# A change to a kernel

A Trainium2 kernel in raw Bass. Each change is traced through the code before it is run; then its result is given, and at the end why.

## The inputs

From the reference program:

~~~python
D_MODEL = 1024
BATCH = 1
SEQ = 256
DEPTH = 1
N_MIXERS = 2
ATT_HEADS = 8
ATT_HEAD_DIM = D_MODEL // ATT_HEADS
MOBA_BLOCK = 256
MOBA_TOPK = 3
MOBA_QUERY_CHUNK = 32
MLSTM_HEADS = 8
MLSTM_DV = D_MODEL // MLSTM_HEADS
MLSTM_DQK = MLSTM_DV // 2
MLSTM_CHUNK = 64
GATE_SOFTCAP = 15.0
D_FF = 4 * D_MODEL
RMS_EPS = 1e-6
N_ATTN_LAYERS = (DEPTH + N_MIXERS - 1) // N_MIXERS
N_MLSTM_LAYERS = DEPTH // N_MIXERS
DEPTH_2 = 2
N_A_LAYERS = DEPTH_2 // 2
N_B_LAYERS = DEPTH_2 - N_A_LAYERS
HGRN_EXPAND = 128
HGRN_HEADS = D_MODEL // HGRN_EXPAND
HGRN_DK = HGRN_EXPAND
HGRN_DV = D_MODEL // HGRN_HEADS
HGRN_D_KEY = HGRN_HEADS * HGRN_DK
HGRN_D_VAL = HGRN_HEADS * HGRN_DV
HGRN_CHUNK = 64
NSA_HEADS = 16
NSA_KV_HEADS = 4
NSA_GROUP = NSA_HEADS // NSA_KV_HEADS
NSA_HEAD_DIM = D_MODEL // NSA_HEADS
NSA_Q_WIDTH = NSA_HEADS * NSA_HEAD_DIM
N_BRANCH = 3
CMP_BLOCK = 32
CMP_STRIDE = 16
CMP_HIDDEN = 256
SEL_BLOCK = 64
N_SELECT = 16
WINDOW = 512
Q_BLOCK = 128
ROPE_THETA = 10000.0
def setup_inputs(seed=0):
    out = dict(first_inputs(seed))
    for name, value in second_inputs(seed + 1).items():
        if name != "x":
            out[name + "_2"] = value
    return out
def setup_inputs(seed=0):
    import zlib
    import numpy as np
    out = dict(_drawn_inputs(seed))
    spreads = {}
    factors = {'ada_b_2': 3.36,
     'norm_mix_2': 8.0,
     'norm_ffn_2': 8.0,
     'hgrn_out_norm_2': 8.0,
     'kv_ada_b_2': 8.0,
     'kv_norm_2': 28.311,
     'nsa_k_norm_2': 28.271,
     'cmp_pos_2': 34.426,
     'nsa_q_norm_2': 28.24}
    for name, (base, spread) in spreads.items():
        noise = np.random.default_rng([zlib.crc32(name.encode()), seed]).standard_normal(out[name].shape)
        drawn = base * np.exp(spread * noise) if base else spread * noise
        out[name] = __import__('jax').numpy.asarray(drawn.astype(out[name].dtype))
    for name, factor in factors.items():
        out[name] = (out[name] * factor).astype(out[name].dtype)
    return out
~~~

## The kernel

This version passes the check below. Parts that the changes do not touch are left out, as marked.

~~~python
from contextlib import ExitStack
import numpy as np
import concourse.bass as bass
from concourse import mybir
F32 = mybir.dt.float32
F32R = mybir.dt.float32r
BF16 = mybir.dt.bfloat16
ALU = mybir.AluOpType
ACT = mybir.ActivationFunctionType
AX = mybir.AxisListType.X
P = 128
T = 256
TT = T // P
D = 1024
# ... lines 15 to 17 left out
HH, DK = 8, 128
LEVELS = [64, 32, 16, 8, 4, 2, 1]
NL = len(LEVELS)
HIN_ORDER = (1, 0, 3, 2)
NH, NKV, NG, DN = 16, 4, 4, 64
FFN = -(-8 * D // (3 * 256)) * 256
CB, CS = 32, 16
NCMP = T // CS - CB // CS + 1
# ... lines 26 to 28 left out
N_QKV, N_ACC, N_FF1, N_HIN, N_FF2, N_KV, N_Q = 3, 1, FF1 // 512, 4, FFN // 256, 2, 1
# ... lines 30 to 32 left out
Q_HIN = Q_FF1 + N_FF1
Q_HOUT = Q_HIN + N_HIN
# ... lines 35 to 51 left out
A_HIN = A_FF1 + N_FF1 - 1
A_HOUT = A_HIN + N_HIN
# ... lines 54 to 58 left out
def constants():
    t = np.arange(P)
    ident = np.eye(P, dtype=np.float32)
    q, k = t[:, None], t[None, :]
# ... lines 63 to 76 stand in the diff
    ang = np.arange(T, dtype=np.float32)[:, None] * inv[None, :].astype(np.float32)
    rope = np.stack([np.cos(ang), np.sin(ang)], 1).astype(np.float32)
    rope = rope.reshape(TT, P, 2 * (DN // 2)).transpose(1, 0, 2).reshape(P, -1)
    tok = np.arange(T).reshape(TT, P).T
    seen = (np.arange(NCMP) * CS + CB - 1)[None, None, :] <= tok[:, :, None]
    cmask = np.stack([np.where(seen, 0.0, NEG), seen.astype(np.float64)], 1).reshape(P, -1)
    selv = np.zeros((P, 2, 8, 16), np.float32)
# ... lines 84 to 90 left out
    return {
        "k_small": f(np.concatenate([ident, rope, cmask, bm, selv.reshape(P, -1)], 1)),
        "k_dist": f(np.concatenate([dist, caus], 1)),
        "k_levels": f(np.concatenate([ml.reshape(P, -1), mask.reshape(P, -1)], 1)),
    }
SMALL = {}
_o = 0
for _n, _w in (("ident", P), ("rope", TT * DN), ("cmask", 2 * TT * NCMP), ("bm", 8), ("selv", 256)):
# ... lines 99 to 105 stand in the diff
            return ctx.enter_context(nc.sbuf_tensor(name, shape, dt))
        def sem(name):
            return ctx.enter_context(nc.semaphore(name))
        raw = sb("raw", [P, 4, 2048])
        whi = sb("whi", [P, 4, 2048], F32R)
        wlo = sb("wlo", [P, 4, 2048], F32R)
        adaw = sb("adaw", [P, 2, 2048])
        adaacc = sb("adaacc", [P, 512])
# ... lines 114 to 118 left out
        gain_b = sb("gain_b", [P, D])
# ... lines 120 to 130 left out
        mhalf = stat[:, 4:36]
        onb = sb("onb", [P, DK])
        zrow = sb("zrow", [1, 512], BF16)
# ... lines 134 to 137 left out
        psum = ctx.enter_context(nc.psum_tensor("psum", [P, 8, 512], F32))
# ... lines 139 to 141 left out
        ident = cst("ident")
        def area(lo, *shape):
            n = int(np.prod(shape))
            v = arena[:, lo:lo + n]
            if len(shape) == 1:
                return v
            names = "abcde"[:len(shape)]
            return v.rearrange(f"p ({' '.join(names)}) -> p {' '.join(names)}", **{k: s for k, s in zip(names, shape)})
# ... lines 150 to 163 left out
        sq = area(1024, 4, T)
        sil = area(2048, TT, T)
        gat = area(2560, TT, T)
        hin = area(0, 4, TT, D)
# ... lines 168 to 182 stand in the diff
        hs = area(16512, 64)
        hsq = gain_b[:, 512:512 + 2 * DK].rearrange("p (i d) -> p i d", i=TT)
        kv = area(0, TT, 6, NKV, DN)
        nq = area(3072, TT, NH, DN)
        nqT = area(5120, 8, T)
        nkT = area(7168, 2, NKV, T)
        nqrT = area(9216, 8, T)
# ... lines 190 to 211 left out
        raw_full = [sem(f"raw_full{s}") for s in range(4)]
        hi_ready = [sem(f"hi_ready{s}") for s in range(4)]
        lo_ready = [sem(f"lo_ready{s}") for s in range(4)]
        used = [sem(f"used{s}") for s in range(4)]
        ada_full = [sem(f"ada_full{s}") for s in range(2)]
        ada_used = [sem(f"ada_used{s}") for s in range(2)]
        ada_step, ada_turned, ada_saved = sem("ada_step"), sem("ada_turned"), sem("ada_saved")
        consts_in, x_in, vec_in = sem("consts_in"), [sem(f"x_in{i}") for i in range(TT)], sem("vec_in")
        vec_turned, vec_saved, c_ready, ones_set = sem("vec_turned"), sem("vec_saved"), sem("c_ready"), sem("ones_set")
        gain_in = sem("gain_in")
        n_sq, n_rstd, n_y, n_turned, n_affine, n_hi, n_x = [sem("n_" + s) for s in ("sq", "rstd", "y", "turned", "affine", "hi", "x")]
        aff_ready = sem("aff_ready")
        p_sq, p_rstd, p_res = [sem("p_" + s) for s in ("sq", "rstd", "res")]
        evac_a, evac_d = sem("evac_a"), sem("evac_d")
        acc_done = sem("acc_done")
        act_done, gate_done, h_turned, h_sq, h_hi, h_lo = [sem(s) for s in ("act_done", "gate_done", "h_turned", "h_sq", "h_hi", "h_lo")]
        bg_turned, bg_saved = sem("bg_turned"), sem("bg_saved")
        a_qk, a_qks, a_s, a_m, a_e, a_pt, a_pts, a_o, a_os = [sem("a_" + s) for s in ("qk", "qks", "s", "m", "e", "pt", "pts", "o", "os")]
# ... lines 230 to 239 stand in the diff
        k_ = {n: sem("k_" + n) for n in ("even", "evens", "wgh", "wgl", "flat", "hid", "hidst", "hidT", "hids", "kc", "kcs", "sq", "rs", "kcd", "kct", "kcts",
                                         "vb", "vbs", "krope", "kT", "kTs", "g", "gs", "qsq", "qn", "qT", "qTs", "qr", "qrT", "qrTs",
                                         "cs", "cm", "ce", "cp", "cT", "cTs", "co", "cos")}
        w_s, w_m, w_e, w_pt, w_pts, w_o, w_os = [sem("w_" + s) for s in ("s", "m", "e", "pt", "pts", "o", "os")]
        out_done = sem("out_done")
        def wait(eng, s, v):
            if not isinstance(v, int) or v > 0:
                eng.wait_ge(s, v)
# ... lines 248 to 256 left out
        def _(sp):
            def free_slot(s, n):
                if isinstance(n, int) and n == Q_CMP + 1:
                    sp.wait_ge(used[s], n)
                elif not isinstance(n, int) or n > 0:
                    wait(sp, hi_ready[s], n)
                    wait(sp, lo_ready[s], n)
            def wide(w, s, n, nb, width=512):
# ... lines 265 to 267 left out
                sp.dma_start(dst, v[:, :, bass.ds(nb * width, width)]).then_inc(raw_full[s], 32)
            def deep(w, s, n, g, kt=2):
# ... lines 270 to 272 left out
                sp.dma_start(dst, v[:, bass.ds(g * kt, kt), :]).then_inc(raw_full[s], 32)
            def gated(w, s, n, fb):
# ... lines 275 to 277 left out
                sp.dma_start(dst[:, :, 0:256], v[:, :, bass.ds(fb * 256, 256)]).then_inc(raw_full[s], 16)
                sp.dma_start(dst[:, :, 256:512], v[:, :, bass.ds(fb * 256 + FFN, 256)]).then_inc(raw_full[s], 16)
            def ada(w, half, m, nb):
                if not isinstance(m, int) or m > 0:
                    sp.wait_ge(ada_used[half], m)
# ... lines 283 to 346 left out
            def mlp2(layer, q0, t, ada_a=None, last=False):
                up2, dn2 = a["ffn_w_in_2"][layer], a["ffn_w_out_2"][layer]
                if not last:
                    gated(up2, 0, t + q0 + 1, t + 1)
# ... lines 351 to 353 left out
                if not last:
                    gated(up2, 1, t + q0 + 1, t + 1)
                deep(dn2, 2, t + q0, 2 * t, kt=1)
# ... lines 357 to 363 stand in the diff
            f2a = A_F2A - 1
            for t in (1, 2):
                mlp2(0, Q_F2A, t, (a["ada_w_2"][2], t + f2a, t + f2a - M_L2))
            with sp.Fori(M_KV - f2a, M_L3 - f2a) as t:
                mlp2(0, Q_F2A, t, (a["kv_ada_w_2"], t + f2a, t - (M_KV - f2a)))
            with sp.Fori(M_L3 - f2a, N_FF2 - 1) as t:
# ... lines 370 to 397 left out
            for i in range(TT):
                sp.wait_ge(p_res, 11 + i)
                sp.dma_start(out[0].rearrange("(i p) d -> p i d", p=P)[:, i, :], res[:, i, :]).then_inc(out_done, 16)
            sp.wait_ge(out_done, 32)
        @block.gpsimd
        def _(pool):
            gp = nc.gpsimd
            chain = Chain(pool, poolc)
# ... lines 406 to 409 left out
            def rsqrt(src, dst, tmp, n, mean, done):
                chain(gp.tensor_scalar(tmp, src, mean, EPS, ALU.mult, ALU.add))
                gp.tensor_tensor(dst, tmp, n, ALU.pow).then_inc(done, 1)
            def norm(j):
                for i in range(TT):
                    pool.wait_ge(n_sq, 2 * j + i + 1)
                    rsqrt(ss[:, i:i + 1], rstd[:, i:i + 1], stat[:, 40 + i:41 + i], mhalf[:, 0:1], 1.0 / D, n_rstd)
            def post(k):
# ... lines 418 to 423 stand in the diff
            post(0)
            pool.wait_ge(p_res, 2)
            gp.dma_start(gain_b[:], a["norm_ffn_post"][0].partition_broadcast(P)).then_inc(gain_in, 16)
            norm(1)
            post(1)
# ... lines 429 to 434 stand in the diff
                h, i = n // 2, n % 2
                if i == 0:
# ... lines 437 to 450 stand in the diff
            pool.wait_ge(n_turned, 20)
            with nc.allow_non_contiguous_dma(reason="small operands"):
                gp.dma_start(knb[:, 0:3, :], a["nsa_k_norm_2"].rearrange("j d -> (j d)").partition_broadcast(P)
                             .rearrange("p (j d) -> p j d", d=DN)).then_inc(knb_in, 16)
                gp.dma_start(knb[:, 3, :], a["nsa_q_norm_2"][0].partition_broadcast(P)).then_inc(knb_in, 16)
                gp.dma_start(wgs, a["nsa_w_q_2"][0].rearrange("(k p) n -> p k n", p=P)[:, :, D:D + 48]).then_inc(nsa_in, 16)
                gp.dma_start(w2s, a["cmp_w2_2"].rearrange("j (h p) d -> p j h d", p=P)).then_inc(nsa_in, 16)
# ... lines 458 to 465 left out
        def _(act):
            sc = nc.scalar
            chain = Chain(act, actc)
            def split(s, n, width=2048):
                act.wait_ge(raw_full[s], 32 * n + 32)
                if not isinstance(n, int) or n > 0:
                    act.wait_ge(used[s], n)
                sc.copy(whi[:, s, 0:width], raw[:, s, 0:width]).then_inc(hi_ready[s], 1)
            def norm(k, j):
                for i in range(TT):
                    act.wait_ge(p_res, 2 * (j - 1) + i + 1)
                    sc.activation(y[:, i, :], res[:, i, :], ACT.Square, accum_out=ss[:, i:i + 1]).then_inc(n_sq, 1)
                norm_high(k)
            def norm_high(k):
                for b in range(4):
                    act.wait_ge(n_affine, 4 * k + b + 1)
                    sc.copy(xhi[:, 2 * b:2 * b + 2, :], xf[:, 2 * b:2 * b + 2, :]).then_inc(n_hi, 1)
            def post(k):
                for i in range(TT):
                    if i == 0:
                        act.wait_ge(acc_done, k + 1)
                    else:
                        act.wait_ge(used[3], ACC_END[k] + 1)
                    sc.activation(y[:, i, :], psum[:, 2 * i:2 * i + 2, :].rearrange("p b n -> p (b n)"), ACT.Square,
                                  accum_out=stat[:, 36 + i:37 + i]).then_inc(p_sq, 1)
            def turn(k):
                for b in range(4):
                    act.wait_ge(t_turned, 4 * k + b + 1)
                    sc.copy(xhi[:, 2 * b:2 * b + 2, :], psum[:, 4 + b, :].rearrange("p (k t) -> p k t", k=2)).then_inc(t_hi, 1)
# ... lines 495 to 545 left out
            def mlp1(t, first=False):
                split(0, t + (Q_FF1 + 1))
                act.wait_ge(used[1], t + (Q_FF1 + 1))
# ... lines 549 to 553 left out
                for b in range(2):
# ... lines 555 to 558 left out
                    sc.copy(hhi[:, 2 * b:2 * b + 2, :], sq[:, 2 * b:2 * b + 2, :]).then_inc(h_hi, 1)
# ... lines 560 to 569 left out
            def act_of(t):
                sec = HIN_ORDER[t]
                act.wait_ge(evac_d, G_HIN + 2 * t + 2)
                act.wait_ge(evac_a, G_HIN + 2 * t + 2)
                x = hin[:, sec, :, :]
                if sec == 1:
                    chain(sc.activation(tmp, x, ACT.Abs))
                    chain(sc.activation(tmp, tmp, ACT.Exp, scale=-1.0))
                    chain(sc.activation(tmp, tmp, ACT.Ln, bias=1.0))
                    sc.activation(hk, x, ACT.Sigmoid, scale=-1.0).then_inc(g_f, 1)
# ... lines 580 to 597 stand in the diff
            for b in range(4):
                sc.copy(ghi[:, :, b * 256:(b + 1) * 256], hin[:, 1, :, b * 256:(b + 1) * 256]).then_inc(g_hi, 1)
            def qk_save(h):
                act.wait_ge(r_qk, h + 1)
                if h >= 2:
                    act.wait_ge(r_s, 2 * h - 2)
                sc.copy(qkTh[h % 2].rearrange("p j t -> p (j t)"), psum[:, 0, :]).then_inc(r_qks, 1)
            def exps(n):
                act.wait_ge(r_e, n + 1)
                if n >= 2:
                    act.wait_ge(r_z, n - 1)
                    act.wait_ge(r_k, n - 1)
                    if n % 2 == 0:
                        act.wait_ge(r_k7, n // 2)
                b = 1 + 2 * (n % 2)
                sc.activation(ee[n % 2], psum[:, b:b + 2, :].rearrange("p b (l t) -> p (b l) t", t=P), ACT.Exp).then_inc(r_ee, 1)
            def out_save(h):
                act.wait_ge(r_o, h + 1)
                wait(act, r_ms, h)
                for i in range(TT):
                    ins = sc.activation(hsq[:, i, :], psum[:, 7, (1 + i) * P:(2 + i) * P], ACT.Square,
                                        accum_out=hs[:, 8 * i + h:8 * i + h + 1])
                ins.then_inc(r_ms, 1)
                sc.copy(hin[:, 0, :, h * DK:(h + 1) * DK],
                        psum[:, 7, P:3 * P].rearrange("p (i d) -> p i d", i=2)).then_inc(r_os, 1)
# ... lines 623 to 635 stand in the diff
            split(1, Q_F2A)
            norm(3, 3)
            split(2, Q_F2A, 1024)
            split(3, Q_F2A, 1024)
            def mlp2(t, q0, hb, first=False, nxt=2048, last=False):
                if not last:
                    split(0, t + (q0 + 1), nxt)
                act.wait_ge(used[1], t + (q0 + 1))
# ... lines 644 to 650 left out
                sc.copy(hhi[:, 0:2, :], psum[:, 6, :].rearrange("p (k t) -> p k t", k=2)).then_inc(h_hi, 1)
# ... lines 652 to 669 left out
            act.wait_ge(used[3], Q_NQ)
# ... lines 671 to 674 left out
            sc.copy(kt2.rearrange("p j h m -> p j (h m)"), psum[:, 5:7, :]).then_inc(k_["evens"], 1)
            act.wait_ge(nsa_in, 32)
            sc.copy(wgh, wgs.rearrange("p k n -> p (k n)")).then_inc(k_["wgh"], 1)
# ... lines 678 to 704 left out
            for i in range(TT):
                last = sc.activation(pc[:, i, :, 0:NCMP], pc[:, i, :, 0:NCMP], ACT.Exp)
# ... lines 707 to 733 left out
        def _(v):
            ve = nc.vector
            chain = Chain(v, dve)
            def split(s, n, width=2048):
                v.wait_ge(hi_ready[s], n + 1)
                ve.tensor_tensor(wlo[:, s, 0:width], raw[:, s, 0:width], whi[:, s, 0:width].bitcast(F32),
                                 ALU.subtract).then_inc(lo_ready[s], 1)
# ... lines 741 to 756 left out
            def ada_save(m, bank=7):
                v.wait_ge(ada_turned, m + 1)
                ve.tensor_copy(adacol[:, bass.ds(m * 4, 4)], psum[:, bank, 0:4]).then_inc(ada_saved, 1)
            def mods(key, gain, upto, n=24):
                c = LCOL[key]
                v.wait_ge(ada_saved, upto)
                v.wait_ge(vec_saved, 2)
                ve.tensor_tensor(adacol[:, c:c + n], adacol[:, c:c + n], bcol[:, c:c + n], ALU.add).then_inc(aff_ready, 1)
# ... lines 765 to 769 left out
            def norm(k, j, shift=True):
                for i in range(TT):
                    v.wait_ge(n_rstd, 2 * j + i + 1)
                    ve.tensor_scalar(y[:, i, :], res[:, i, :], rstd[:, i:i + 1], None, ALU.mult).then_inc(n_y, 1)
                for b in range(4):
                    affine(k, j, b, shift)
                    if b:
                        low(k, b - 1)
                low(k, 3)
            def affine(k, j, b, shift=True):
                v.wait_ge(n_turned, 4 * j + b + 1)
                for q in range(2):
                    kt = 2 * b + q
                    src = psum[:, 4 + b, q * T:(q + 1) * T]
# ... lines 784 to 788 left out
            def low(k, b):
                v.wait_ge(n_hi, 4 * k + b + 1)
                ve.tensor_tensor(xlo[:, 2 * b:2 * b + 2, :], xf[:, 2 * b:2 * b + 2, :],
                                 xhi[:, 2 * b:2 * b + 2, :].bitcast(F32), ALU.subtract).then_inc(n_x, 1)
# ... lines 793 to 797 left out
            def evac(n, p, dst):
                v.wait_ge(used[2 * p + 1], n + 1)
                ve.tensor_copy(dst, psum[:, 2 * p + 1, 0:dst.shape[-1]]).then_inc(evac_d, 1)
# ... lines 801 to 806 stand in the diff
                    else:
                        v.wait_ge(used[3], ACC_END[k] + 1)
                    if k < 2:
# ... lines 810 to 815 left out
                    ve.tensor_tensor(res[:, i, :], res[:, i, :], y[:, i, :], ALU.add).then_inc(p_res, 1)
            def gate_save(k, bank=4):
                v.wait_ge(bg_turned, k + 1)
                ve.tensor_copy(gain_b[:, :], psum[:, bank:bank + 2, :].rearrange("p b n -> p (b n)")).then_inc(bg_saved, 1)
# ... lines 820 to 838 left out
            for h in range(H1 + 3):
                if 1 <= h <= H1:
# ... lines 841 to 846 left out
                    ve.tensor_reduce(m[:, 1:2], psum[:, 2 + g % 2, P:384], AX, ALU.max, negate=True).then_inc(a_m, 1)
# ... lines 848 to 877 left out
            def mlp1(t, first=False):
# ... lines 879 to 886 left out
                for b in range(2):
                    v.wait_ge(h_hi, 2 * t + b + 1)
                    ve.tensor_tensor(hlo[:, 2 * b:2 * b + 2, :], sq[:, 2 * b:2 * b + 2, :],
                                     hhi[:, 2 * b:2 * b + 2, :].bitcast(F32), ALU.subtract).then_inc(h_lo, 1)
# ... lines 891 to 893 left out
            with v.Fori(1, N_FF1) as t:
                mlp1(t)
            split(2, Q_HIN)
            mods(0, VR["mix2"], 6)
            residual(1)
# ... lines 899 to 913 stand in the diff
                    ve.scalar_tensor_tensor(hin[:, 1, :, :].rearrange("p i n -> p (i n)"), hin[:, 1, :, :].rearrange("p i n -> p (i n)"),
                                            0.0, tmp.rearrange("p i n -> p (i n)"), ALU.min, ALU.subtract).then_inc(g_d, 1)
            for b in range(4):
# ... lines 917 to 962 stand in the diff
            ada(A_HOUT, 1)
# ... lines 964 to 969 stand in the diff
            split(2, Q_F2A, 1024)
            split(3, Q_F2A, 1024)
            def mlp2(t, q0, hb, gb, m=None, first=False, nxt=2048, last=False):
                if not last:
                    split(0, t + (q0 + 1), nxt)
                if m is not None:
                    ada(m, 0)
                for i in range(TT):
                    v.wait_ge(act_done, 2 * t + (gb + 16 + i + 1))
                    ve.tensor_tensor(gat[:, i, :], sil[:, i, :], psum[:, 4 + i, 256:512], ALU.mult).then_inc(gate_done, 1)
# ... lines 980 to 988 left out
                ve.tensor_tensor(hlo[:, 0:2, :], psum[:, 6, :].rearrange("p (k t) -> p k t", k=2),
                                 hhi[:, 0:2, :].bitcast(F32), ALU.subtract).then_inc(h_lo, 1)
# ... lines 991 to 1183 left out
        def _(pe):
            te = nc.tensor
            def mm(dst, lhsT, rhs, start=True, stop=True, open_=False):
                return te.matmul(dst, lhsT, rhs, start=start, stop=stop, skip_group_check=open_)
# ... lines 1188 to 1192 left out
            def norm(j, ada_upto=0, gates=0):
                wait(pe, ada_saved, ada_upto)
                wait(pe, bg_saved, gates)
                for i in range(TT):
                    pe.wait_ge(n_y, 2 * j + i + 1)
                    for kt in range(KD):
                        b, q = kt // 2, kt % 2
                        ins = te.transpose(psum[:, 4 + b, q * T + i * P:q * T + (i + 1) * P], y[:, i, kt * P:(kt + 1) * P], ident)
                        if i == TT - 1 and q == 1:
                            ins.then_inc(n_turned, 1)
# ... lines 1203 to 1213 left out
            def project(n, g, width=512, fresh=None):
                for p in range(2):
# ... lines 1216 to 1218 left out
                    for half in range(2):
                        s = 2 * p + half
                        item_ready(s, n)
                        if fresh is not None and p == 0:
                            pe.wait_ge(n_x, 4 * fresh + 2 * half + 2)
                        for i in range(TT):
                            for k in range(4):
                                kt = 4 * half + k
# ... lines 1227 to 1233 stand in the diff
                    for i in range(TT):
                        for f in range(2):
                            for k in range(2):
                                kt = 2 * s + k
                                ins = three(psum[:, 2 * i + f, :], xhi[:, kt, i * P:(i + 1) * P], xlo[:, kt, i * P:(i + 1) * P],
                                            s, k * D + f * 512, 512, kt == 0, kt == KD - 1)
                        if s == 3 and i == 0:
                            ins.then_inc(acc_done, 1)
# ... lines 1242 to 1247 stand in the diff
                    ins = mm(psum[:, bank, c:c + 1], adaacc[:, c * P:(c + 1) * P], ones[:])
# ... lines 1249 to 1254 stand in the diff
                ins.then_inc(bg_turned, 1)
            def open_acc():
                for b in range(4):
                    mm(psum[:, b, :], zrow[0:1, 0:P], zrow[0:1, :], True, False, True)
# ... lines 1259 to 1261 left out
            te.transpose(psum[:, 0, 128:240], vrow2[0:112, :], ident[0:112, 0:112]).then_inc(vec_turned, 1)
# ... lines 1263 to 1267 left out
            with pe.Fori(1, N_QKV) as t:
                project(t + Q_QKV, 2 * t)
                pe.wait_ge(ada_saved, t + A_QKV)
# ... lines 1271 to 1274 left out
            for h in range(H1 + 3):
# ... lines 1276 to 1283 left out
                if 1 <= h <= H1:
# ... lines 1285 to 1291 left out
                    mm(psum[:, 2 + g % 2, P:384], x[:, P:T], x[:, T:2 * T], False, True, True).then_inc(a_s, 1)
# ... lines 1293 to 1314 left out
            def up(n, fresh=None):
                for s in range(2):
                    item_ready(s, n)
                    if fresh is not None:
                        pe.wait_ge(n_x, 4 * fresh + 2 * s + 2)
# ... lines 1320 to 1324 left out
                    ins.then_inc(used[s], 1)
            def down(n, kts, last=False, slots=(2, 3)):
                for s in slots:
# ... lines 1328 to 1336 left out
                    ins.then_inc(used[s], 1)
            def hidden1(t):
                pe.wait_ge(act_done, 2 * t + 2)
                for b in range(2):
                    if b == 1:
                        pe.wait_ge(ada_saved, t + A_FF1)
# ... lines 1343 to 1350 left out
            with pe.Fori(1, N_FF1) as t:
                up(t + Q_FF1)
                pe.wait_ge(h_lo, 2 * t)
# ... lines 1354 to 1357 left out
            pe.wait_ge(h_lo, 2 * N_FF1)
            down(Q_FF1 + N_FF1 - 1, 2, last=True)
            norm(2, ada_upto=A_HIN)
            for t in range(N_HIN):
# ... lines 1362 to 1378 stand in the diff
                ins.then_inc(r_qk, 1)
            def exponents(n):
                h, i = n // 2, n % 2
                if i == 0:
                    pe.wait_ge(g_lo, h // 2 + 1)
                if n >= 2:
                    pe.wait_ge(r_ee, n - 1)
                parts = [(0, MLr[:, 0:512]), (512, MLr[:, 512:1024])] if i == 0 else [(0, MLr[:, 0:512]), (512, MLr[:, 512:896]), (896, MLx)]
                e = psum[:, 1 + 2 * i:3 + 2 * i, :].rearrange("p b n -> p (b n)")
                for c0, m in parts:
                    for x in (ghi, glo):
                        ins = mm(e[:, c0:c0 + m.shape[-1]], x[:, i, h * DK:(h + 1) * DK], m, x is ghi, x is glo)
                ins.then_inc(r_e, 1)
            def second(x, m):
                return x.rearrange("p (j s r) -> p j s r", s=2, r=m)[:, :, 1, :]
            def scores(n):
# ... lines 1395 to 1410 stand in the diff
                mm(psum[:, 7, 2 * P:3 * P], x[:, 2, :], hin[:, 2, 0, c], False, True).then_inc(r_o, 1)
            heads_qk(0)
# ... lines 1413 to 1432 stand in the diff
                pe.wait_ge(gate_done, 2 * t + (gb + 2))
                for q in range(2):
                    for i in range(TT):
                        ins = te.transpose(psum[:, 6, q * T + i * P:q * T + (i + 1) * P], gat[:, i, q * P:(q + 1) * P], ident)
                ins.then_inc(h_turned, 1)
            def mlp2(q0, hb, gb, fresh, m0=None):
# ... lines 1439 to 1441 left out
                with pe.Fori(1, N_FF2) as t:
                    up(t + q0)
                    pe.wait_ge(h_lo, t + hb)
                    down(t + (q0 - 1), 1)
                    if m0 is not None:
                        pe.wait_ge(ada_saved, t + m0)
                        ada(t + m0)
                    mlp2_hidden(t, gb)
                pe.wait_ge(h_lo, hb + N_FF2)
# ... lines 1451 to 1453 left out
            for t in range(N_KV):
                project(Q_KV + t, G_KV + 2 * t, 384, fresh=None if t else 4)
                wait(pe, ada_saved, A_KV + t)
# ... lines 1457 to 1550 left out
            for w in range(2 * NH + 2):
                if w < 2 * NH:
# ... lines 1553 to 1557 left out
                    kT = nkT[r:r + 64, b, hq // NG, :]
# ... lines 1559 to 1605 left out
~~~

## The check

Each version is built for the chip and then run in the instruction-level simulator with its race detector on. The run must end, and the outputs must be finite and agree with the reference within bounds. A version can fail by a data race, a semaphore race, a deadlock, NaN or inf, wrong values, a read of memory that it has not written, or a refusal by the build. The simulator fills memory that was never written with NaN and refuses most reads of bytes that still belong to an earlier tile.

## Change 1, to the kernel above

~~~diff
--- before.py
+++ after.py
@@ -63,14 +63,15 @@
     dist = np.concatenate([np.where(k <= q, k - q, NEG), k - (q + P) + 0 * q, np.where(k <= q, k - q, NEG)], 1)
     caus = np.concatenate([np.where(k <= q, 0, NEG), 0.0 * (k + q), np.where(k <= q, 0, NEG)], 1)
     ml = np.zeros((P, NL + 2, P), np.float32)
-    mask = np.zeros((P, NL + 1, P), np.float32)
+    mask = np.zeros((P, NL - 1, P // 2), np.float32)
     u, x = t[:, None], t[None, :]
     for i, m in enumerate(LEVELS):
         mid = x // (2 * m) * (2 * m) + m
         second = x >= mid
         ml[:, i] = np.where(second, (u >= mid) & (u <= x), (u > x) & (u < mid))
-        mask[:, i] = (u // (2 * m) == x // (2 * m)) & (u < mid) & (x >= mid)
-    mask[:, NL] = ident
+        if i:
+            later = x[:, (x[0] // m) % 2 == 1]
+            mask[:, i - 1] = (u // (2 * m) == later // (2 * m)) & (u < later // (2 * m) * (2 * m) + m)
     ml[:, NL] = u > x
     ml[:, NL + 1] = u <= x
     inv = 1.0 / (10000.0 ** (np.arange(0, DN, 2, dtype=np.float32) / np.float32(DN)))
@@ -99,7 +100,7 @@
     SMALL[_n] = (_o, _o + _w)
     _o += _w
 SMALL_W = _o
-LEV_W = (NL + 2) * P + (NL + 1) * P
+LEV_W = (NL + 2) * P + (NL - 1) * (P // 2)
 def build(nc, a, out):
     with ExitStack() as ctx:
         def sb(name, shape, dt=F32):
@@ -168,15 +169,17 @@
         hk = area(8192, TT, D)
         lev = area(10240, LEV_W)
         ML = lev[:, 0:(NL + 2) * P].rearrange("p (l t) -> p l t", t=P)
-        MK = lev[:, (NL + 2) * P:LEV_W].rearrange("p (l t) -> p l t", t=P)
-        spare = adaw[:].rearrange("p j (c l t) -> p (j c) l t", c=2, t=P)
-        ee = [area(12416, NL + 1, P), area(13440, NL + 1, P)]
-        qe = [area(14464, NL + 1, P), spare[:, 0]]
-        ke = [spare[:, 1], spare[:, 2]]
-        pm = spare[:, 3]
-        qkTh = [area(15488, 2, T), adaacc[:].rearrange("p (j t) -> p j t", j=2)]
-        am = [area(16000, 3, P), gain_b[:, 0:384].rearrange("p (j t) -> p j t", j=3)]
-        ke7 = [area(16384, P), gain_b[:, 384:512]]
+        MK = lev[:, (NL + 2) * P:LEV_W].bitcast(mybir.dt.uint32).rearrange("p (l t) -> p l t", t=P // 2)
+        identm = ident.bitcast(mybir.dt.uint32)
+        spare = adaw[:].rearrange("p j n -> p (j n)")
+        def levels(x, n):
+            return x.rearrange("p (l t) -> p l t", l=n)
+        ee = [area(11776, NL + 1, P), area(12800, NL + 1, P)]
+        qe = [[area(13824, NL, P), area(14720, NL, P)], [levels(spare[:, 1024 * j:1024 * j + 1024], NL + 1) for j in range(2)]]
+        ke = [levels(spare[:, 2048 + 768 * j:2816 + 768 * j], NL - 1) for j in range(2)]
+        qkTh = [area(15616, 2, T), adaacc[:].rearrange("p (j t) -> p j t", j=2)]
+        am = [area(16128, 3, P), gain_b[:, 0:384].rearrange("p (j t) -> p j t", j=3)]
+        ke7 = [gain_b[:, 384:512], gain_b[:, 768:896]]
         ghi, glo = [x[:].rearrange("p k t -> p (k t)").rearrange("p (i n) -> p i n", i=TT) for x in (xhi, xlo)]
         MLr = hhi[:].rearrange("p k t -> p (k t)")
         MLx = hlo[:, 0, 0:P]
@@ -230,10 +233,10 @@
         t_turned, t_hi, t_x = sem("t_turned"), sem("t_hi"), sem("t_x")
         lev_in, onb_in, dist_in, bias_ready = sem("lev_in"), sem("onb_in"), sem("dist_in"), sem("bias_ready")
         g_d, g_f = sem("g_d"), sem("g_f")
-        r_qk, r_qks, r_e, r_ee, r_z, r_k, r_s, r_m, r_am, r_o, r_os = [
-            sem("r_" + s) for s in ("qk", "qks", "e", "ee", "z", "k", "s", "m", "am", "o", "os")]
+        r_qk, r_qks, r_e, r_ee, r_z, r_k, r_s, r_am, r_o, r_os = [
+            sem("r_" + s) for s in ("qk", "qks", "e", "ee", "z", "k", "s", "am", "o", "os")]
         r_k7 = sem("r_k7")
-        g_hi, g_lo, ml_ready, s_zero = sem("g_hi"), sem("g_lo"), sem("ml_ready"), sem("s_zero")
+        g_hi, g_lo, ml_ready, am_clear = sem("g_hi"), sem("g_lo"), sem("ml_ready"), sem("am_clear")
         r_ms, r_rs, r_n = sem("r_ms"), sem("r_rs"), sem("r_n")
         nsa_in, knb_in = sem("nsa_in"), sem("knb_in")
         dve, actc, poolc = sem("dve_chain"), sem("act_chain"), sem("pool_chain")
@@ -357,7 +360,7 @@
                 deep(dn2, 3, t + q0, 2 * t + 1, kt=1)
             gated(a["ffn_w_in_2"][0], 0, Q_F2A, 0)
             gated(a["ffn_w_in_2"][0], 1, Q_F2A, 0)
-            sp.wait_ge(r_am, 2 * HH)
+            sp.wait_ge(r_am, HH)
             for half in range(2):
                 ada_block(A_HOUT, half)
             mlp2(0, Q_F2A, 0)
@@ -418,6 +421,11 @@
                 for i in range(TT):
                     pool.wait_ge(p_sq, 2 * k + i + 1)
                     rsqrt(stat[:, 36 + i:37 + i], stat[:, 38 + i:39 + i], stat[:, 42 + i:43 + i], mhalf[:, 0:1], 1.0 / D, p_rstd)
+            hs4 = hs.rearrange("p (w i h) -> p w i h", w=4, i=TT)
+            def pair_rsqrt(p):
+                pool.wait_ge(r_ms, 2 * p + 2)
+                x = [hs4[:, w, :, 2 * p:2 * p + 2] for w in range(3)]
+                rsqrt(x[0], x[1], x[2], mhalf[:, 0:4].rearrange("p (i h) -> p i h", i=TT), 1.0 / DK, r_rs)
             norm(0)
             gp.dma_start(onb[:], a["hgrn_out_norm_2"][0].partition_broadcast(P)).then_inc(onb_in, 16)
             gp.dma_start(gain_b[:], a["norm_mix_post"][0].partition_broadcast(P)).then_inc(gain_in, 16)
@@ -429,6 +437,9 @@
             pool.wait_ge(p_res, 4)
             norm(2)
             gp.dma_start(lev, a["k_levels"]).then_inc(lev_in, 16)
+            pool.wait_ge(n_x, 12)
+            gp.memset(am[0], 0.0)
+            gp.memset(am[1], 0.0).then_inc(am_clear, 1)
             pool.wait_ge(ada_used[0], A_HOUT)
             pool.wait_ge(ada_used[1], A_HOUT)
             for n in range(2 * HH):
@@ -437,14 +448,15 @@
                     pool.wait_ge(r_qks, h + 1)
                 pool.wait_ge(r_ee, n + 1)
                 if n >= 2:
-                    pool.wait_ge(r_s, n - i)
+                    pool.wait_ge(r_s, n - 1)
                 kT = qkTh[h % 2][:, 1, i * P:(i + 1) * P]
-                gp.tensor_tensor(ke[i][:, 0:NL, :], ee[i][:, 0:NL, :], kT.unsqueeze(1).to_broadcast([P, NL, P]),
+                gp.tensor_tensor(ke[i][:, 0:NL - 1, :], ee[i][:, 0:NL - 1, :], kT.unsqueeze(1).to_broadcast([P, NL - 1, P]),
                                  ALU.mult).then_inc(r_k, 1)
                 if i == 0:
                     gp.tensor_tensor(ke7[h % 2], ee[0][:, NL, :], kT, ALU.mult).then_inc(r_k7, 1)
-            pool.wait_ge(r_ms, HH)
-            rsqrt(hs[:, 0:16], hs[:, 16:32], hs[:, 32:48], mhalf[:, 0:16], 1.0 / DK, r_rs)
+                elif h % 2 and h > 1:
+                    pair_rsqrt((h - 3) // 2)
+            pair_rsqrt(HH // 2 - 1)
             norm(3)
             norm(4)
             pool.wait_ge(n_x, 24)
@@ -580,18 +592,20 @@
                 elif sec != 2:
                     sc.activation(x, x, ACT.Silu).then_inc(g_f, 1)
             for t, sec in enumerate(HIN_ORDER):
+                last = t == N_HIN - 1
                 for p in range(2):
                     split(2 * p, Q_HIN + t + 1)
                     evac(Q_HIN + t, p, hin[:, sec, 0, p * 512:(p + 1) * 512])
-                    split(2 * p + 1, Q_HIN + t + 1)
+                    if not (last and p):
+                        split(2 * p + 1, Q_HIN + t + 1)
                     if p == 0 and t:
                         act_of(t - 1)
-            act_of(3)
-            act.wait_ge(lev_in, 16)
-            act.wait_ge(h_lo, 2 * N_FF1)
-            act.wait_ge(used[3], Q_HIN)
-            sc.copy(MLr, ML[:, 0:NL + 1, :].rearrange("p l t -> p (l t)"))
-            sc.copy(MLx, ML[:, NL + 1, :]).then_inc(ml_ready, 1)
+                if t == 0:
+                    act.wait_ge(lev_in, 16)
+                    act.wait_ge(h_lo, 2 * N_FF1)
+                    act.wait_ge(used[3], Q_HIN)
+                    sc.copy(MLr, ML[:, 0:NL + 1, :].rearrange("p l t -> p (l t)"))
+                    sc.copy(MLx, ML[:, NL + 1, :]).then_inc(ml_ready, 1)
             act.wait_ge(g_d, 1)
             act.wait_ge(used[3], Q_HOUT)
             act.wait_ge(ada_turned, A_HOUT)
@@ -623,13 +637,14 @@
             qk_save(0)
             exps(0)
             exps(1)
-            for n in range(2 * HH):
-                if n % 2 == 0 and n // 2 + 1 < HH:
-                    qk_save(n // 2 + 1)
-                if n + 2 < 2 * HH:
-                    exps(n + 2)
-                if n % 2 == 0 and n:
-                    out_save(n // 2 - 1)
+            split(3, Q_HOUT)
+            for h in range(HH):
+                if h + 1 < HH:
+                    exps(2 * h + 2)
+                    qk_save(h + 1)
+                    exps(2 * h + 3)
+                if h:
+                    out_save(h - 1)
             out_save(HH - 1)
             turn(1)
             split(0, Q_F2A)
@@ -801,6 +816,8 @@
             def residual(k):
                 if k < 2:
                     v.wait_ge(gain_in, 16 * k + 16)
+                else:
+                    v.wait_ge(bg_saved, k - 1)
                 for i in range(TT):
                     if i == 0:
                         v.wait_ge(acc_done, k + 1)
@@ -899,15 +916,18 @@
             norm(2, 2)
             split(3, Q_HIN)
             tmp = area(12416, TT, D)
+            hg = hin[:, 3, :, :].rearrange("p i (h d) -> p (i h) d", d=DK)
             for t, sec in enumerate(HIN_ORDER):
                 for p in range(2):
                     split(2 * p, Q_HIN + t + 1)
                     if p == 0:
                         ada(A_HIN + t, 0)
                     evac(Q_HIN + t, p, hin[:, sec, 1, p * 512:(p + 1) * 512])
-                    split(2 * p + 1, Q_HIN + t + 1)
                     if p == 0:
+                        split(1, Q_HIN + t + 1)
                         ada(A_HIN + t, 1)
+                    elif t < N_HIN - 1:
+                        split(3, Q_HIN + t + 1)
                 ada_save(A_HIN + t)
                 if t == 1:
                     v.wait_ge(g_f, 1)
@@ -917,46 +937,56 @@
                 v.wait_ge(g_hi, b + 1)
                 ve.tensor_tensor(glo[:, :, b * 256:(b + 1) * 256], hin[:, 1, :, b * 256:(b + 1) * 256],
                                  ghi[:, :, b * 256:(b + 1) * 256].bitcast(F32), ALU.subtract).then_inc(g_lo, 1)
+            v.wait_ge(g_f, 3)
+            v.wait_ge(onb_in, 16)
+            chain(ve.tensor_tensor(hg, hg, onb[:].unsqueeze(1).to_broadcast([P, 2 * HH, DK]), ALU.mult))
             def q_part(n):
                 h, i = n // 2, n % 2
                 if i == 0:
                     v.wait_ge(r_qks, h + 1)
                 v.wait_ge(r_ee, n + 1)
-                if n >= 2:
-                    v.wait_ge(r_s, n - 1)
+                if n >= 4:
+                    v.wait_ge(r_s, n - 3)
                 w = NL + i
-                ve.tensor_tensor(qe[i][:, 0:w, :], ee[i][:, 0:w, :], qkTh[h % 2][:, 0, i * P:(i + 1) * P].unsqueeze(1)
+                ve.tensor_tensor(qe[i][h % 2][:, 0:w, :], ee[i][:, 0:w, :], psum[:, 0, i * P:(i + 1) * P].unsqueeze(1)
                                  .to_broadcast([P, w, P]), ALU.mult).then_inc(r_z, 1)
+            def second(x, m):
+                return x.rearrange("p i (j s r) -> p i j s r", s=2, r=m)[:, :, :, 1, :]
+            def pick(h):
+                x, s5 = am[h % 2][:, 0:2, :], psum[:, 5:7, :]
+                v.wait_ge(r_s, 2 * h + 2)
+                wait(v, r_o, h - 1)
+                chain(ve.tensor_copy(x[0:64, :, 64:128], s5[0:64, :, 0:64]))
+                for l, m in enumerate(LEVELS[1:]):
+                    src = s5[:, :, 64 + 64 * l:128 + 64 * l] if m > 1 else \
+                        psum[:, 7, 384:512].rearrange("p (i t) -> p i t", i=2)
+                    chain(ve.copy_predicated(second(x, m), MK[:, l, :].rearrange("p (j r) -> p j r", r=m).unsqueeze(1)
+                                             .to_broadcast([P, 2, 64 // m, m]), src.rearrange("p i (j r) -> p i j r", r=m)))
+                ve.copy_predicated(x, identm.unsqueeze(1).to_broadcast([P, 2, P]), s5[:, :, 384:512])
+                ve.tensor_copy(am[h % 2][:, 2, :], psum[:, 7, 0:P]).then_inc(r_am, 1)
+            def normed(p):
+                v.wait_ge(r_rs, p + 1)
+                v.wait_ge(r_os, 2 * p + 2)
+                for h in (2 * p, 2 * p + 1):
+                    for i in range(TT):
+                        o = hin[:, 0, i, h * DK:(h + 1) * DK]
+                        ins = ve.scalar_tensor_tensor(o, o, hs[:, 16 + 8 * i + h:17 + 8 * i + h], hin[:, 3, i, h * DK:(h + 1) * DK],
+                                                      ALU.mult, ALU.mult)
+                ins.then_inc(r_n, 1)
             v.wait_ge(ada_used[0], A_HOUT)
             v.wait_ge(ada_used[1], A_HOUT)
-            hg = hin[:, 3, :, :].rearrange("p i (h d) -> p (i h) d", d=DK)
             q_part(0)
-            for n in range(2 * HH):
-                h, i = n // 2, n % 2
-                if n + 1 < 2 * HH:
-                    q_part(n + 1)
-                v.wait_ge(r_s, n + 1)
-                wait(v, r_am, n)
-                ve.tensor_tensor(pm, psum[:, 5:7, :].rearrange("p b (l t) -> p (b l) t", t=P), MK, ALU.mult).then_inc(r_m, 1)
-                v.wait_ge(r_m, n + 1)
-                wait(v, r_o, h - 1)
-                ins = ve.tensor_reduce(am[h % 2][:, i, :], pm.rearrange("p l t -> p t l"), AX, ALU.add)
-                if i == 1:
-                    ins = ve.tensor_copy(am[h % 2][:, 2, :], psum[:, 7, 0:P])
-                ins.then_inc(r_am, 1)
-            v.wait_ge(g_f, 3)
-            v.wait_ge(onb_in, 16)
-            chain(ve.tensor_tensor(hg, hg, onb[:].unsqueeze(1).to_broadcast([P, 2 * HH, DK]), ALU.mult))
-            v.wait_ge(r_os, HH)
-            gate_save(0, 1)
-            v.wait_ge(r_rs, 1)
+            q_part(1)
+            split(3, Q_HOUT)
+            v.wait_ge(am_clear, 1)
             for h in range(HH):
-                for i in range(TT):
-                    o = hin[:, 0, i, h * DK:(h + 1) * DK]
-                    ins = ve.scalar_tensor_tensor(o, o, hs[:, 16 + 8 * i + h:17 + 8 * i + h], hin[:, 3, i, h * DK:(h + 1) * DK],
-                                                  ALU.mult, ALU.mult)
-                if h % 2:
-                    ins.then_inc(r_n, 1)
+                if h + 1 < HH:
+                    q_part(2 * h + 2)
+                    q_part(2 * h + 3)
+                pick(h)
+                if h % 2 and h > 1:
+                    normed((h - 3) // 2)
+            normed(HH // 2 - 1)
             turn(1)
             mods(1, VR["ffn2"], 12)
             ada(A_HOUT, 0)
@@ -964,6 +994,7 @@
             split(0, Q_F2A)
             split(1, Q_F2A)
             ada_save(A_HOUT)
+            gate_save(0)
             residual(2)
             gate_save(1)
             norm(3, 3)
@@ -1227,7 +1258,7 @@
                                 ins = three(psum[:, 2 * p + i, 0:width], xhi[:, kt, i * P:(i + 1) * P], xlo[:, kt, i * P:(i + 1) * P],
                                             s, k * width, width, kt == 0, kt == KD - 1)
                         ins.then_inc(used[s], 1)
-            def accumulate(n, turned, m=None):
+            def accumulate(n, turned, m=None, gated=None):
                 for s in range(4):
                     item_ready(s, n)
                     pe.wait_ge(t_x, 4 * turned + s + 1)
@@ -1242,6 +1273,8 @@
                     ins.then_inc(used[s], 1)
                     if s == 2 and m is not None:
                         ada(m)
+                    if s == 2 and gated is not None:
+                        gate(gated, 0)
             def ada(m, bank=7):
                 pe.wait_ge(ada_used[1], m + 1)
                 for c in range(4):
@@ -1249,6 +1282,7 @@
                 ins.then_inc(ada_turned, 1)
             def gate(key, k, bank=4):
                 pe.wait_ge(aff_ready, ("order", 0, 1, 2, "kv", 3).index(key))
+                wait(pe, bg_saved, k)
                 for kt in range(KD):
                     c = LCOL[key] + 16 + kt
                     ins = mm(psum[:, bank + kt // 4, (kt % 4) * P:(kt % 4 + 1) * P], adacol[:, c:c + 1].to_broadcast([P, P]), ident)
@@ -1362,17 +1396,13 @@
                 project(Q_HIN + t, G_HIN + 2 * t, fresh=None if t else 2)
                 wait(pe, ada_saved, A_HIN + t)
                 ada(A_HIN + t)
-            pe.wait_ge(ada_saved, A_HOUT)
             pe.wait_ge(evac_a, G_KV)
             pe.wait_ge(evac_d, G_KV)
             pe.wait_ge(g_f, 2)
-            for b in (5, 6):
-                ins = mm(psum[:, b, :], zrow[0:1, 0:P], zrow[0:1, :])
-            ins.then_inc(s_zero, 1)
-            pe.wait_ge(s_zero, 1)
             def heads_qk(h):
                 if h:
                     pe.wait_ge(r_qks, h)
+                    pe.wait_ge(r_z, 2 * h)
                 for j, src in enumerate((hin[:, 0], hk)):
                     for i in range(TT):
                         ins = te.transpose(psum[:, 0, j * T + i * P:j * T + (i + 1) * P], src[:, i, h * DK:(h + 1) * DK], ident)
@@ -1395,16 +1425,25 @@
                 h, i = n // 2, n % 2
                 pe.wait_ge(r_z, n + 1)
                 pe.wait_ge(r_k, n + 1)
-                wait(pe, r_m, n)
-                for l, m in enumerate(LEVELS):
-                    mm(second(psum[:, 5 + l // 4, (l % 4) * P:(l % 4 + 1) * P], m), ke[i][:, l, :], second(qe[i][:, l, :], m))
+                wait(pe, r_am, h)
+                qT, kT = [qkTh[h % 2][:, j, i * P:(i + 1) * P] for j in range(2)]
+                for l, m in enumerate(LEVELS[:-1]):
+                    for z in range(2 if l else 1):
+                        mm(psum[64 * z:64 * z + 64, 5 + i, 64 * l:64 * l + 64], ke[i][:, l, 64 * z:64 * z + 64],
+                           second(qe[i][h % 2][:, l, :], m))
+                for z in range(2):
+                    ins = mm(psum[64 * z:64 * z + 64, 5 + i, 384:512], kT[:, 64 * z:64 * z + 64], qT)
                 if i == 1:
                     wait(pe, r_os, h)
+                    for i2 in range(TT):
+                        for z in range(2):
+                            mm(psum[64 * z:64 * z + 64, 7, 384 + 64 * i2:448 + 64 * i2],
+                               qkTh[h % 2][:, 1, i2 * P + 64 * z:i2 * P + 64 * z + 64], second(qe[i2][h % 2][:, NL - 1, :], 1))
                     pe.wait_ge(r_k7, h + 1)
-                    mm(psum[:, 7, 0:P], ke7[h % 2], qe[1][:, NL, :])
-                mm(psum[:, 6, 384:512], qkTh[h % 2][:, 1, i * P:(i + 1) * P], qkTh[h % 2][:, 0, i * P:(i + 1) * P]).then_inc(r_s, 1)
+                    ins = mm(psum[:, 7, 0:P], ke7[h % 2], qe[1][h % 2][:, NL, :])
+                ins.then_inc(r_s, 1)
             def outputs(h):
-                pe.wait_ge(r_am, 2 * h + 2)
+                pe.wait_ge(r_am, h + 1)
                 x, c = am[h % 2], slice(h * DK, (h + 1) * DK)
                 mm(psum[:, 7, P:2 * P], x[:, 0, :], hin[:, 2, 0, c])
                 mm(psum[:, 7, 2 * P:3 * P], x[:, 1, :], hin[:, 2, 1, c], True, False)
@@ -1413,20 +1452,21 @@
             pe.wait_ge(ml_ready, 1)
             exponents(0)
             exponents(1)
-            for n in range(2 * HH):
-                if n % 2 == 0 and n // 2 + 1 < HH:
-                    heads_qk(n // 2 + 1)
-                if n + 2 < 2 * HH:
-                    exponents(n + 2)
-                scores(n)
-                if n % 2 == 0 and n:
-                    outputs(n // 2 - 1)
-            pe.wait_ge(r_ee, 2 * HH)
-            gate(0, 0, 1)
+            pe.wait_ge(ada_saved, A_HOUT)
+            for h in range(HH):
+                if h + 1 < HH:
+                    exponents(2 * h + 2)
+                    exponents(2 * h + 3)
+                    heads_qk(h + 1)
+                if h:
+                    outputs(h - 1)
+                scores(2 * h)
+                scores(2 * h + 1)
             outputs(HH - 1)
             turn(1, hin[:, 0, :, :], r_n)
-            pe.wait_ge(bg_saved, 1)
-            accumulate(Q_HOUT, 1, A_HOUT)
+            accumulate(Q_HOUT, 1, A_HOUT, 0)
+            gate(1, 1)
+            norm(3, gates=2)
             gate(1, 1)
             norm(3, gates=2)
             def mlp2_hidden(t, gb):
~~~

### Trace

1. Hunks in order.
 - constants: `mask` shrinks to `[P, NL - 1, P // 2]`; the identity layer goes.
 - `LEV_W` becomes 9·128 + 6·64 = 1536.
 - Views: `MK` as uint32, `identm`, `ee`, `qe` (now per head parity), `ke`, `qkTh`, `am`, `ke7` move inside arena, `adaw` and `gain_b`; `pm` goes.
 - Semaphores: `r_m`, `s_zero` go; `am_clear` comes.
 - sp: `r_am` wait becomes `HH`.
 - pool: `pair_rsqrt`, memsets of `am`, `r_s` wait `n - 1`, six levels of `ke`.
 - act: `split(3, Q_HOUT)` moves later, the `ML` copy moves earlier, main loop is per head.
 - vector: `residual` waits `bg_saved`; `pick` and `normed` replace multiply and reduce; `gate_save(0)` moves after `ada_save(A_HOUT)`, bank 4.
 - PE: `accumulate` takes `gated`; `gate` waits `bg_saved`; zeroing of banks 5 and 6 goes; `scores`, `outputs` and the main loop change; the tail gets `accumulate(Q_HOUT, 1, A_HOUT, 0)`, `gate(1, 1)`, `norm(3, gates=2)` as added lines, above the same two lines kept as context.

2. Space inside the arena. `lev` spans 10240 to 11776; `ee` to 12800 and 13824; `qe` for tile 0 is 896 each, to 14720 and 15616; `qkTh[0]` to 16128; `am[0]` to 16512, where `hs` begins. In `spare`, `qe[1]` takes 0 to 2048 and `ke` 2048 to 3584 of 4096. `ke7` at 384:512 and 768:896 misses `am[1]` (0:384) and `hsq` (512:768). No overlap. `tmp` (12416 to 14464) overlaps `ee`, but `exps(0)` waits `r_e`, which follows `g_lo`, which the vector queue issues after its `tmp` read.

3. Does `pick` read PSUM that nobody wrote, now that zeroing is gone? Level 0 writes partitions 0 to 63, columns 0:64, and `s5[0:64, :, 0:64]` reads just those. Levels 1 to 5 write both halves at `64 * l`; `pick` reads `64 + 64 * l` for its shifted index, so 64 to 384. Level m=1 sits in bank 7 at 384:512 and the diagonal in 384:512 of banks 5 and 6. All are written with `start` defaulting to true. Parts of `am` never picked are zero through `am_clear`, which the vector queue awaits.

4. Do the operands suit the engines? Matmul outputs start at partition 0 or 64 with 64 columns; `copy_predicated` has one PSUM data input and an SBUF mask at partition 0. The Trainium skill allows the vector engine one PSUM tensor input. This stands.

5. Head loop, h=0. PE: `exponents(2)` waits `r_ee` 1, `exponents(3)` waits 2, `heads_qk(1)` waits `r_qks` 1 and `r_z` 2. Vector has issued `q_part(0)` and `q_part(1)`, so `r_z` reaches 2 before `pick(0)`. ACT: `exps(2)` waits `r_e` 3, `r_z` 1, `r_k` 1, `r_k7` 1; pool supplies the last two from n=0. Then `qk_save(1)`, `exps(3)`. Scores 0 and 1 give `r_s` 2 and `pick(0)` gives `r_am` 1.

6. Middle trip, h=3: `outputs(2)` waits `r_am` 3, before `scores(6)`, which waits `r_am` 3. At tile 1, `wait(pe, r_os, 3)` holds the bank 7 writes until `out_save(2)` has read. Last trip h=7: pool's `pair_rsqrt(2)` waits `r_ms` 6, from `out_save(5)`; `normed(2)` waits `r_rs` 3 and `r_os` 6. `r_am` ends at 8, matching sp's `HH`. No cycle appears.

7. Bank 0 is now read by the vector engine in `q_part` as well as copied by ACT. `q_part` waits `r_qks`, so ACT has finished; the next `heads_qk(h)` waits `r_z` 2h, so the vector reads have finished. Ordered.

8. `accumulate` with gate 0: after s=2 the PE has seen `t_x` 7, so slices b=0 and 1 in banks 4 and 5 are consumed. `gate(0, 0)` writes those two banks. Vector reaches `gate_save(0)` and raises `bg_saved` to 1 before `residual(2)`. Bank 7's `ada` waits `ada_used[1]`, raised after vector's `turn(1)`. This closes.

9. The tail of the PE stream now reads: `accumulate(Q_HOUT, 1, A_HOUT, 0)`, `gate(1, 1)`, `norm(3, gates=2)`, `gate(1, 1)`, `norm(3, gates=2)`. Is the second pair really extra, or the old pair displaced? The hunk header goes from 20 to 21 lines, and counting the printed lines gives 20 and 21 only with both pairs present. The two gate and norm calls are duplicated.

10. First pair. `gate(1, 1)` waits `aff_ready` 2 and `bg_saved` 1, writes banks 4 and 5. Vector: `residual(2)`, then `gate_save(1)` raises `bg_saved` to 2, then `norm(3, 3)` writes `y`, raising `n_y` to 8. PE `norm(3, gates=2)` waits `bg_saved` 2 and `n_y` 7 and 8, writes banks 4 to 7, and takes `n_turned` from 12 to 16.

11. Second pair. Does anything hold it until the vector engine has consumed the first? `gate` waits `aff_ready` 2 and `bg_saved` 1, both already met. It then writes with `psum[:, bank + kt // 4, ...]`, banks 4 and 5. At that time vector's `affine(3, 3, 0)`, released by `v.wait_ge(n_turned, 13)`, reads `src = psum[:, 4 + b, ...]`, bank 4, and b=1 reads bank 5. No semaphore raised by those reads is awaited by the second `gate`. PE issues it straight after the transposes, so writer and reader of the same bytes are unordered.

12. The second `norm(3, gates=2)` is no better: `n_y` 8 and `bg_saved` 2 are old values, so its transposes rewrite banks 4 to 7 while `affine` reads them. The skill's PSUM page adds that a TensorE write and a VectorE read of one bank and quadrant at once is an error, so the same bytes need a semaphore, which is absent.

13. Could identical contents excuse it? No: `gate` puts gain products in banks 4 and 5, not the transposed `y`, and the detector concerns ordering. Counts also drift: `n_turned` reaches 20 where 16 belongs, so `pool.wait_ge(n_turned, 20)` and `norm(4)`'s waits for 17 to 20 pass early, and `bg_turned` is one ahead. These are later consequences.

14. Does a hang precede this? Steps 5, 6, 8 and 10 show each wait met up to the duplicate. The second pair's own waits are met at once, so it issues rather than stalls.

15. Ranking: the head loop's rework holds on the printed lines. The certain fault is the repeated `gate(1, 1)` and `norm(3, gates=2)`, whose PSUM writes to banks 4 and 5 race vector's `affine` reads on every schedule; wrong values and early waits come behind it. The forecast is a data race.

Verdict before the run: it fails with a data race (chance of passing: 3 in 100).

### Result

The version failed with a data race.

~~~text
PsumBankConflict: PSUM bank conflict (core 0): DVE READ(psum) and the earlier PE WRITE(psum) both use PSUM bank 4, partitions 0-31, and nothing orders them: the earlier instruction is PE instruction #2370 and engine DVE is only synchronized with PE instructions through #2360.
Prior Instruction I-5736 :  PE Matmult out=[dt.float32@psum_set+2432:[[4096, 128], [1, 128]]] in=[dt.float32@small_set:[[580, 128], [1, 128]], dt.float32@adacol_set+43:[[112, 128], [0, 128]]] start_tensor_calc=True stop_tensor_calc=True tile_size=(128, 128) tile_position=(0, 0) 
Current Instruction I-2657 : DVE TensorScalarPtr wait:S[n_turned]>=13 out=[dt.float32@arena_set+14544:[[16592, 128], [1, 256]]] in=[dt.float32@psum_set+2048:[[4096, 128], [1, 256]], dt.float32@gs_set:[[8, 128], [1, 1]], dt.float32@sh_set:[[8, 128], [1, 1]]] op0=AluOpType.mult reverse0=False op1=AluOpType.add reverse1=False apply_transpose=False is_tensor_scalar_addr=False is_scalar_tensor_tensor=False is_tensor_tensor_scan=False negate_second_output=False 
~~~

## Trying a fix

Step 11 found this. The PE write #2370 at psum offset 2432 is column 384 of bank 4, the fourth matmul of the repeated `gate(1, 1)`; the DVE read, behind `n_turned` 13, is ordered only through #2360. A repair must leave one `gate(1, 1)` and one `norm(3, gates=2)`.

~~~diff
--- before.py
+++ after.py
@@ -1468,6 +1468,4 @@
             gate(1, 1)
             norm(3, gates=2)
-            gate(1, 1)
-            norm(3, gates=2)
             def mlp2_hidden(t, gb):
                 pe.wait_ge(gate_done, 2 * t + (gb + 2))
~~~

With one pair left, PE issues no second `gate(1, 1)` write to banks 4 and 5 behind the transposes that `affine` reads. `n_turned` ends the norm at 16 and `bg_turned` at 2, as the later waits expect, and the remaining `gate(1, 1)` is held by `bg_saved` 1. The remaining risk is in code after this point: `residual` and `gate` carry new `bg_saved` waits, and some later calls are left out. The run had already passed the reworked head loop, so that risk is small. Chance of passing: 93 in 100.

The patched version passed the check.

The run confirms the cause: with one `gate(1, 1)` and one `norm(3, gates=2)` the check ends clean, and the later `bg_saved` waits that the forecast doubted passed too. The patch cures the fault by removing the second writer, adds no order and gives up no part of the rework. The rest of the change was tested only as a whole, and the patched version was not run on a chip.

## Why change 1 failed

The rule that decides the case is that two engines' accesses to one PSUM bank and quadrant must be ordered, whatever the addresses. It comes from the check's message and from the Trainium skill's page on PSUM. Before the change the pair stood once, so no second gate followed the transposes.

A chip could go wrong too (not run): that page says colliding accesses raise `PSUM_COLLISION` and readers mostly get wrong data.

The trace in hindsight. The verdict before the run was right, by the real cause. Steps 9 to 11 decided it, and they hold. One detail is off, without bearing on the verdict: step 4's "64 columns" does not fit every matmul, since the diagonal ones write columns 384:512 and `psum[:, 7, 0:P]` is a full 128 by 128 output.

Steps 11 and 12 argue from the same bytes, which holds for `kt` 0 and 1 against the reported read and for the other `kt` against later `affine` reads. The reported pair shares the bank and not the bytes: the read takes columns 0 to 255 and the write 384 to 511.

The count drift of step 13 is absent from the patched version, where the pair runs once, and its effect was not seen in a run. Step 8 rests partly on left-out lines, namely those that raise `t_x` and vector's `ada` body. The patched version keeps the reworked head loop and passes, which supports steps 2 to 8 in the simulator.

To carry over. When a diff adds calls next to identical context lines, count the calls in the result and check that a repeated producer is ordered, by its own wait or through a chain of waits, after the consumer's reads of the first pass. For two engines in PSUM, compare the accesses by bank and quadrant.
